# A change to a kernel

A Trainium2 kernel in raw Bass. Each change is traced through the code before it is run; then its result is given, and at the end why.

## The inputs

From the reference program:

~~~python
D_MODEL = 1024
BATCH = 1
SEQ = 256
DEPTH = 1
DEC_BATCH = 8
DEC_SEQ = 1
PAST_LEN = 2048
PAGE_SIZE = 128
N_META = 16
RET_HEADS = 4
RET_DK = 128
RET_DV = 256
RET_QK = RET_HEADS * RET_DK
RET_V = RET_HEADS * RET_DV
CHUNK = 128
LEAD_PAD = (-N_META) % CHUNK
ROPE_BASE = 10000.0
POOL_WINDOWS = (2, 4, 8, 16)
POOL_GROUPS = 4
POOL_GROUP_DIM = D_MODEL // 8
POOL_WIDTH = POOL_GROUPS * POOL_GROUP_DIM
POOL_BUF = max(POOL_WINDOWS) - 1
N_EXPERTS = 32
TOP_K = 4
D_FF = D_MODEL
SWIGLU_LIMIT = 7.0
SWIGLU_ALPHA = 1.702
MOE_BLOCK = 128
EPS = 1e-6
IN_WIDTHS = (RET_QK, RET_QK, RET_V, RET_V, POOL_WIDTH, D_MODEL, D_MODEL)
IN_TOTAL = sum(IN_WIDTHS)
IN_SPLITS = tuple(int(s) for s in np.cumsum(IN_WIDTHS)[:-1])
kernel_name = "gated_retention_pool_moe_step"
_drawn_inputs = setup_inputs
def setup_inputs(seed: int = 0) -> dict:
    key = jax.random.key(seed)
    ks = jax.random.split(key, 24)
    f32 = jnp.float32
    nrm = lambda k, shape, s: jax.random.normal(k, shape, f32) * s
    return {
        "x_prompt": nrm(ks[0], (BATCH, SEQ, D_MODEL), 1.0),
        "x_sample": nrm(ks[1], (DEC_BATCH, DEC_SEQ, D_MODEL), 1.0),
        "state_ret": nrm(ks[2], (DEPTH, DEC_BATCH, RET_HEADS, RET_DK, RET_DV), 0.5),
        "state_pool": nrm(ks[3], (DEPTH, DEC_BATCH, POOL_BUF, POOL_WIDTH), 1.0),
        "meta_tokens": nrm(ks[4], (N_META, D_MODEL), 1.0),
        "norm_mix": 1.0 + nrm(ks[5], (DEPTH, D_MODEL), 0.05),
        "w_in": nrm(ks[6], (DEPTH, D_MODEL, IN_TOTAL), D_MODEL ** -0.5),
        "ret_gn": 1.0 + nrm(ks[7], (DEPTH, RET_V), 0.05),
        "pool_w": nrm(ks[8], (DEPTH, POOL_GROUPS, POOL_GROUP_DIM, POOL_GROUP_DIM), POOL_GROUP_DIM ** -0.5),
        "pool_scale": 1.0 + nrm(ks[9], (DEPTH, POOL_WIDTH), 0.05),
        "w_ret_branch": nrm(ks[10], (DEPTH, RET_V, D_MODEL), RET_V ** -0.5),
        "w_pool_branch": nrm(ks[11], (DEPTH, POOL_WIDTH, D_MODEL), POOL_WIDTH ** -0.5),
        "w_out": nrm(ks[12], (DEPTH, D_MODEL, D_MODEL), D_MODEL ** -0.5),
        "norm_ffn": 1.0 + nrm(ks[13], (DEPTH, D_MODEL), 0.05),
        "w_router": nrm(ks[14], (DEPTH, D_MODEL, N_EXPERTS), D_MODEL ** -0.5),
        "b_router": nrm(ks[15], (DEPTH, N_EXPERTS), 0.01),
        "w_gate_up": nrm(ks[16], (DEPTH, N_EXPERTS, D_MODEL, 2 * D_FF), D_MODEL ** -0.5),
        "b_gate_up": nrm(ks[17], (DEPTH, N_EXPERTS, 2 * D_FF), 0.02),
        "w_down": nrm(ks[18], (DEPTH, N_EXPERTS, D_FF, D_MODEL), D_FF ** -0.5),
        "b_down": nrm(ks[19], (DEPTH, N_EXPERTS, D_MODEL), 0.02),
        "norm_final": 1.0 + nrm(ks[20], (D_MODEL,), 0.05),
    }
def setup_inputs(seed=0):
    import zlib
    import numpy as np
    out = dict(_drawn_inputs(seed))
    spreads = {}
    factors = {'b_gate_up': 5.648, 'b_down': 6.54}
    for name, (base, spread) in spreads.items():
        noise = np.random.default_rng([zlib.crc32(name.encode()), seed]).standard_normal(out[name].shape)
        drawn = base * np.exp(spread * noise) if base else spread * noise
        out[name] = __import__('jax').numpy.asarray(drawn.astype(out[name].dtype))
    for name, factor in factors.items():
        out[name] = (out[name] * factor).astype(out[name].dtype)
    return out
~~~

## The kernel

This version passes the check below. Parts that the changes do not touch are left out, as marked.

~~~python
from contextlib import ExitStack
import numpy as np
import concourse.bass as bass
from concourse import mybir
F32 = mybir.dt.float32
F32R = mybir.dt.float32r
I32 = mybir.dt.int32
U32 = mybir.dt.uint32
ALU = mybir.AluOpType
ACT = mybir.ActivationFunctionType
AX = mybir.AxisListType
P = 128
D = 1024
KD = D // P
NPR, NS, NM = 256, 8, 16
NT = NPR + NS
NA = NT + NM
H, DK, DV = 4, 128, 256
PG = 4
WINDOWS = (2, 4, 8, 16)
PBUF = 15
NE = 32
TOPK = 4
CAP = 64
NPASS = -(-NT // CAP)
NPAIR = NE // 2
ALPHA, LIMIT = 1.702, 7.0
EPS = 1e-6
PAST = 2048
FAR = 4096.0
UNIT = 2048
SLOT = 2 * UNIT
RING = 8
RING_EARLY = 6
KC = KD // 2
HEAD = [(0, "gu", k) for k in range(KC)] + [(1, "gu", k) for k in range(KC)]
DOWN = [(0, "dn", q) for q in range(KC)]
BODY = [(0, "gu", k) for k in range(KC)] + DOWN + [(1, "gu", k) for k in range(KC)]
LAST = HEAD + DOWN + [(1, "dn", q) for q in range(KC)]
PASS = len(HEAD) + (NPAIR - 2) * len(BODY) + len(LAST)
assert PASS % RING == 0 and 2 * len(BODY) % RING == 0 and NPAIR % 2 == 0
ADDS = KD * (NPAIR - 1)
GATHERS = NPAIR + 1
V0, K0, Q0, P0, G0, GA0, GB0 = 0, 8, 12, 16, 20, 28, 36
PROJ = [*range(8, 16), *range(4, 8), *range(0, 4), *range(24, 28), *range(16, 24), *range(28, 36), *range(36, 44)]
N_IN = len(PROJ)
T_POOL, T_YB, T_YA, T_OUT, T_END = 44, 48, 56, 64, 72
AUX_BANKS = {}
AUX_AFTER = {n: [] for n in range(-1, T_END)}
def _aux(after, name, banks):
    AUX_BANKS[name] = banks
    AUX_AFTER[after].append(name)
# ... lines 53 to 71 left out
AUX = [a for n in range(-1, T_END) for a in AUX_AFTER[n]]
AUX_AT = {a: i for i, a in enumerate(AUX)}
def bank_owner(i):
    last = 0
    for j in range(i):
        if set(AUX_BANKS[AUX[j]]) & set(AUX_BANKS[AUX[i]]):
            last = j + 1
    return last
CHUNKS = ([("in", n) for n in range(0, N_IN, 2)] + [("pb", c) for c in range(2)]
          + [("ret", c) for c in range(4)] + [("out", c) for c in range(4)])
MIX_SLOTS = 4
C_PB = N_IN // 2
C_RET, C_OUT = C_PB + 2, C_PB + 6
def last_tile(i):
    kind, c = CHUNKS[i]
    return {"in": c + 1, "pb": T_YB + 4 * c + 3, "ret": T_YA + 2 * c + 1, "out": T_OUT + 2 * c + 1}[kind]
ROOT_AFTER = {21: 0, 23: 1, 34: 2}
CONST = {}
_o = 0
for _n, _w in (("ident", 128), ("eps", 4), ("before", 128), ("ones", 128), ("iota", CAP), ("experts", NE), ("passes", 8),
               ("cos", NA), ("sin", NA), ("mask", H * P), ("q_dec", H * P), ("k_dec", H), ("meta_dec", 1),
               ("of_row", NS)):
    CONST[_n] = (_o, _w)
    _o += _w
N_CONST = _o + (-_o) % 4
EARLY = CONST["before"][0]
N_KEPT = CONST["cos"][0]
def constants():
    c = np.zeros((P, N_CONST), np.float32)
    def put(name, v):
        o, w = CONST[name]
        c[:, o:o + w] = v
# ... lines 104 to 118 left out
    put("mask", np.concatenate(mask, 1))
    put("q_dec", np.concatenate([np.exp((i + 1) * g[h]) for h in range(H)])[None])
    put("k_dec", np.exp((P - 1 - i)[:, None] * g[None]))
    meta, of_row = np.zeros((P, 1), np.float32), np.zeros((P, NS), np.float32)
    for h in range(H):
        meta[32 * h + NS:32 * h + NS + NM, 0] = np.exp((NM - 1 - np.arange(NM, dtype=np.float32)) * g[h])
        of_row[32 * h:32 * h + NS] = np.eye(NS)
    put("meta_dec", meta)
    put("of_row", of_row)
    put("eps", EPS)
    return c
def log_decay():
    return np.log1p(-np.exp2(np.float32(-5.0) - np.arange(H, dtype=np.float32))).astype(np.float32)
CHUNK_DEC = [float(np.exp(np.float32(P) * g)) for g in log_decay()]
STEP_DEC = [float(np.exp(g)) for g in log_decay()]
def build(nc, ins, outs):
    x_prompt, x_sample, state_ret, state_pool, meta = (
        ins[n] for n in ("x_prompt", "x_sample", "state_ret", "state_pool", "meta_tokens"))
    y_prompt, y_sample, ret_prompt, pool_prompt, ret_sample, pool_sample = outs
    with ExitStack() as ctx:
        def sem(name):
            return ctx.enter_context(nc.semaphore(name))
        mixer_only = ExitStack()
        def sb(name, n, dt=F32, where=ctx):
            return where.enter_context(nc.sbuf_tensor(name, [P, n], dt))
        def msb(name, n):
            return sb(name, n, F32, mixer_only)
        ring = sb("ring", RING_EARLY * SLOT)
        def slot(s):
            if s < RING_EARLY:
                return ring[:, s * SLOT:(s + 1) * SLOT]
            return late_ring[:, (s - RING_EARLY) * SLOT:(s - RING_EARLY + 1) * SLOT]
        def unit(u):
            return ring[:, u * UNIT:(u + 1) * UNIT]
        early = [4 * UNIT]
        def in_ring(n):
            o = early[0]
            early[0] += n
            assert early[0] <= 8 * UNIT
            return ring[:, o:o + n]
        state_s = in_ring(4 * H * DV).rearrange("p (s h v) -> p s h v", s=4, h=H)
        k_only = in_ring(2 * DK).rearrange("p (s d) -> p s d", s=2)
        rope_x = in_ring(2 * NA).rearrange("p (s t) -> p s t", s=2)
        rope_y = in_ring(2 * NA).rearrange("p (s t) -> p s t", s=2)
# ... lines 163 to 168 left out
        consts = sb("consts", N_KEPT)
        def const(name):
            o, w = CONST[name]
            return consts[:, o:o + w] if o < N_KEPT else mix_consts[:, o - N_KEPT:o - N_KEPT + w]
        ident, ones = const("ident"), const("ones")
        z_T = sb("z_T", KD * NT).rearrange("p (k t) -> p k t", k=KD)
        y_T = z_T
# ... lines 176 to 200 left out
        mix_consts = msb("mix_consts", N_CONST - N_KEPT)
# ... lines 202 to 222 left out
        ret_s = rs.rearrange("p (s h v) -> p s h v", s=2, h=H)
        sc = msb("sc", 2 * H * P)
        scores = sc.rearrange("p (c h i) -> p c h i", c=2, h=H)
        qd_all = msb("qd", 2 * H * P)
        qd = qd_all.rearrange("p (c h i) -> p c h i", c=2, h=H)
        match = qd_all[:, 0:3 * TOPK * NE].rearrange("p (t j e) -> p t j e", t=3, j=TOPK)
        pool_w = msb("pool_w", PG * P).rearrange("p (g e) -> p g e", g=PG)
        w_router = msb("w_router", KD * NE).rearrange("p (k e) -> p k e", k=KD)
        b_router = msb("b_router", NE)
        squares = qk[:, D:2 * D]
        squares_last, squares_sum = (sc[:, a:a + 3 * P] for a in (0, 3 * P))
        both_squares = sc[:, 0:6 * P]
        mixer_only.close()
        late_ring = sb("late_ring", (RING - RING_EARLY) * SLOT)
        x_T = sb("x_T", KD * P).rearrange("p (k j c) -> p k j c", k=KD, j=2)
        act_T = sb("act_T", 2 * KD * CAP).rearrange("p (j k c) -> p j k c", j=2, k=KD)
        h_raw = sb("h_raw", 2 * D).rearrange("p (j f) -> p j f", j=2)
        hg, hu, hs = (sb(n, KD * CAP).rearrange("p (m c) -> p m c", m=KD) for n in ("hg", "hu", "hs"))
        out_hi, out_lo = sb("out_hi", D, F32R), sb("out_lo", D, F32R)
# ... lines 242 to 254 left out
        psum = ctx.enter_context(nc.psum_tensor("psum", [P, 8, 512], F32))
        def banks(a, n=1):
            return psum[:, a:a + n].rearrange("p b c -> p (b c)")
        def y_tok(t):
            return banks((0, 2, 6)[t], 2)
        Y_HALVES = [(n, t) for n in range(2) for t in (0, 1, 2)]
# ... lines 261 to 272 left out
        tile_done, act_took, dve_took = sem("tile_done"), sem("act_took"), sem("dve_took")
        aux_done, aux_took, roped = sem("aux_done"), sem("aux_took"), sem("roped")
        pooled_ready, k_only_ready, k_meta_ready, few_cleared = (
            sem(n) for n in ("pooled_ready", "k_only_ready", "k_meta_ready", "few_cleared"))
        outer_read, o_s_ready, ret_out = sem("outer_read"), sem("o_s_ready"), sem("ret_out")
        spread_ready, spread_rooted = sem("spread_ready"), sem("spread_rooted")
        zeroed = sem("zeroed")
        y_squared, y_turned, xn_ready, router_ready, totals_done = (
            sem(n) for n in ("y_squared", "y_turned", "xn_ready", "router_ready", "totals_done"))
        squares_summed = sem("squares_summed")
        logits_done, neg_ready, exp_ready, chosen_ready, placed, passes_ready, place_ready = (
            sem(n) for n in ("logits_done", "neg_ready", "exp_ready", "chosen_ready", "placed", "passes_ready",
                             "place_ready"))
        dve_step, act_step, pool_step = sem("dve_step"), sem("act_step"), sem("pool_step")
        used, half_done = sem("used"), sem("half_done")
        one_hot_ready, pair_hot_ready, gated_ready, gathered, x_ready = (
            sem(n) for n in ("one_hot_ready", "pair_hot_ready", "gated_ready", "gathered", "x_ready"))
        raw_ready, hidden_turned, hidden_took, silu_ready, act_ready = (
            sem(n) for n in ("raw_ready", "hidden_turned", "hidden_took", "silu_ready", "act_ready"))
        gate_biased, gate_clipped, up_clipped = sem("gate_biased"), sem("gate_clipped"), sem("up_clipped")
# ... lines 293 to 303 left out
            def __init__(self, eng, s):
                self.eng, self.s, self.n, self.base = eng, s, 0, 0
            def __call__(self, ins):
                self.n += 1
                ins.then_inc(self.s, 1)
                return ins
            def wait(self):
                self.eng.wait_ge(self.s, self.n + self.base)
        def wait_taken(eng, n):
            if n < T_YB:
                eng.wait_ge(act_took, n + 1)
            else:
                eng.wait_ge(dve_took, n - T_YB + 1)
        TILES = ((0, P), (P, P), (2 * P, NS))
        gu_w = ins["w_gate_up"].rearrange("l e (k p i) f -> (l e) p k (i f)", p=P, i=2)
        dn_w = ins["w_down"].rearrange("l e (k p i) f -> (l e) p k (i f)", p=P, i=2)
        def chunk_slot(chunks, c, b=0):
            return (c if chunks is HEAD else len(HEAD) + b * len(BODY) + c) % RING
        def chunk_number(r, chunks, p, c):
            if chunks is HEAD:
                return PASS * r + c
            return PASS * r + len(BODY) * (p - 1) + len(HEAD) + c
        def counts(chunks, n, s, b=0):
            return sum(32 if chunks[c][1] == "dn" else 16 for c in range(n) if chunk_slot(chunks, c, b) == s)
        def chunk_there(r, chunks, p, c, b=0):
            s = chunk_slot(chunks, c, b)
            head, first, second, final = (counts(chunk, len(chunk), s, i) for chunk, i in (
                (HEAD, 0), (BODY, 0), (BODY, 1), (LAST, 0)))
            half = (first + second) // 2
            whole = (head + half * (NPAIR - 2) + final) * r
            if chunks is HEAD:
                return whole + counts(HEAD, c + 1, s)
            return whole + head + half * (p - b - 1) + first * b + counts(chunks, c + 1, s, b)
        def load_chunk(sp, chunks, p, c, b=0):
# ... lines 338 to 349 left out
            else:
                for f in range(2):
                    for i in range(2):
                        o = i * UNIT + f * D
                        src = dn_w[bass.ds(e + i, 1), :, k, f * D:(f + 1) * D].rearrange("a p f -> p (a f)")
                        sp.dma_start(slot(s)[:, o:o + D], src).then_inc(last_in if f else expert_in[s], 16)
        block = ctx.enter_context(nc.Block())
        @block.sync
        def _(sp):
# ... lines 359 to 397 left out
            for i in range(C_PB, len(CHUNKS)):
                mix_chunk(i)
            sp.wait_ge(dve_took, T_OUT - T_YB)
            for s in range(RING_EARLY, RING):
                load_chunk(sp, HEAD, None, s)
# ... lines 403 to 405 left out
            def stream(r, chunks, p, b=0):
                for c in range(len(chunks)):
                    sp.wait_ge(used, chunk_number(r, chunks, p, c) - RING + 1)
                    load_chunk(sp, chunks, p, c, b)
# ... lines 410 to 431 left out
        def _(pool):
# ... lines 433 to 452 left out
            def only_k(b):
                if b >= 2:
                    pool.wait_ge(aux_done, AUX_AT[("outer", b - 2)] + 1)
                nc.gpsimd.tensor_scalar(k_only[:, b % 2], k_few, const("of_row")[:, b:b + 1], None,
                                        ALU.mult).then_inc(k_only_ready, 1)
            pool.wait_ge(consts_in, 32)
            pool.wait_ge(aux_took, AUX_AT[("k", 3)] + 1)
            nc.gpsimd.tensor_scalar(k_meta, k_few, const("meta_dec"), None, ALU.mult).then_inc(k_meta_ready, 1)
            only_k(0)
            only_k(1)
            n = NM + NPR
            for g, w in enumerate(WINDOWS):
                pool.wait_ge(act_took, P0 + g + 1)
                src, lag = p_ext[:, g], 1
                for i in range(g + 1):
# ... lines 468 to 483 left out
            nc.gpsimd.tensor_tensor(w_router, w_router, norm_ffn.rearrange("p (k e) -> p k e", e=1).broadcast_to(
                [P, KD, NE]), ALU.mult).then_inc(router_ready, 1)
            pool.wait_ge(aux_took, AUX_AT[("o", 1)] + 1)
            nc.gpsimd.memset(both_squares, 0.0).then_inc(zeroed, 1)
# ... lines 488 to 512 left out
        def _(pe):
            mm = pe.matmul
            def aux(a):
# ... lines 516 to 561 left out
                elif kind == "o":
                    c = a[1]
                    before = ("s_meta",) if c == 0 else ("s_next", 0)
                    pe.wait_ge(aux_took, max(AUX_AT[("score", c)], AUX_AT[before]) + 1)
                    for h in range(H):
                        o = banks(bank, 2)[:, h * DV:(h + 1) * DV]
                        mm(o, scores[:, c, h], v_tok[:, c, h * DV:(h + 1) * DV], start=True, stop=False)
                        last = mm(o, qd[:, c, h], ret_s[:, c, h], start=False, stop=True)
                elif kind == "ptok":
                    pe.wait_ge(act_took, P0 + PG)
                    for g in range(PG):
                        pe.transpose(banks(bank)[0:PBUF, g * P:(g + 1) * P], p_ext[:, g, NM + NPR - PBUF:], ident)
# ... lines 574 to 587 left out
                    for t in range(2):
                        last = pe.transpose(banks(bank)[:, t * P:(t + 1) * P], normed[:, t, j * P:(j + 1) * P], ident)
                last.then_inc(aux_done, 1)
            def read_state(b):
                pe.wait_ge(aux_took, AUX_AT[("outer", b)] + 1)
                for h in range(H):
                    last = mm(psum[32 * h:32 * h + 32, 3, 0:DV], q_only[:, h, b], state_s[:, b % 4, h], start=b == 0,
                              stop=b == NS - 1)
                last.then_inc(outer_read, 1)
            def add_logits(d):
                pe.wait_ge(dve_took, T_OUT + d - T_YB + 1)
                for t in (0, 2, 1):
                    c0, n = TILES[t]
                    last = mm(psum[0:n, 3, t * NE:(t + 1) * NE], y_T[:, d, c0:c0 + n], w_router[:, d],
                              start=d == 0 and t == 0, stop=False)
                if d == KD - 1:
                    last.then_inc(logits_done, 1)
            def add_squares(of, final):
                for t in range(3):
                    last = mm(psum[:, 3, 3 * NE + t:3 * NE + t + 1], of[:, t * P:(t + 1) * P], ones[:, 0:1], start=False,
                              stop=final and t == 2)
                return last
            pe.wait_ge(ident_in, 16)
            for t in range(3):
                pe.wait_ge(x_in[t], 32 if t == 2 else 16)
                for k in range(KD):
                    last = pe.transpose(psum[:, k, t * P:(t + 1) * P], tok[:, t, k * P:(k + 1) * P], ident)
# ... lines 615 to 617 left out
            pe.wait_ge(kept, 2)
            pe.transpose(psum[:, 1, 0:28], rows[0:28, 0:P], ident[0:28, 0:28]).then_inc(params_turned, 1)
            pe.wait_ge(rstd_ready, 1)
            for t, n in enumerate((P, P, NS + NM)):
                last = mm(psum[:, 0, t * P:t * P + n], rstd[:, t:t + 1].broadcast_to([P, P]), ident[:, 0:n], start=True,
                          stop=True)
            last.then_inc(rstd_turned, 1)
            for n in range(T_END):
                if n >= 3:
                    wait_taken(pe, n - 3)
                o = psum[:, n % 3]
                if n < N_IN:
                    i, width = n // 2, (NA if n < G0 else NT)
                    w = unit(8 + i % MIX_SLOTS).rearrange("p (k n) -> p k n", k=KD)
                    cols = (n % 2) * P
                    x, nk = u_T, KD
                elif n < T_YB:
                    width, nk = NT, 1
                    if n == T_POOL:
                        pe.wait_ge(misc_in, 3 * 16)
                    g = n - T_POOL
                    pe.wait_ge(pooled_ready, g + 1)
                    mm(o[:, 0:NT], pool_w[:, g], pooled[:, g], start=True, stop=True).then_inc(tile_done, 1)
                    continue
                elif n < T_YA:
# ... lines 643 to 645 left out
                    if d == 0:
                        pe.wait_ge(act_took, T_YB)
                else:
                    d = n - (T_YA if n < T_OUT else T_OUT)
# ... lines 650 to 655 left out
                    if n == T_OUT:
                        pe.wait_ge(dve_took, T_OUT - T_YB)
                pe.wait_ge(wmix_in[i % MIX_SLOTS], 16 * (i // MIX_SLOTS + 1))
                if n == 0:
                    pe.wait_ge(rstd_row_ready, 1)
                if n == 1:
                    pe.wait_ge(params_ready, 1)
                    pe.wait_ge(kept, KD)
                for k in range(nk):
                    if n == 0:
                        pe.wait_ge(u_ready, k + 1)
                    last = mm(o[:, 0:width], w[:, k, cols:cols + P], x[:, k, 0:width], start=k == 0, stop=k == nk - 1)
                    if n > T_OUT and k == nk // 2 - 1:
                        if n == T_OUT + 1:
                            pe.wait_ge(router_ready, 1)
                        add_logits(n - T_OUT - 1)
                last.then_inc(tile_done, 1)
                for a in AUX_AFTER[n]:
                    aux(a)
                if 25 <= n < 25 + NS:
                    read_state(n - 25)
            pe.wait_ge(y_squared, KD - 1)
            add_squares(squares_sum, False)
            add_logits(KD - 1)
            pe.wait_ge(y_squared, KD)
            add_squares(squares_last, True).then_inc(squares_summed, 1)
            for t, (c0, n) in enumerate(TILES):
                for d in range(KD):
                    last = pe.transpose(banks((4, 6, 0)[t], 2)[0:n, d * P:(d + 1) * P], y_T[:, d, c0:c0 + n], ident)
                last.then_inc(y_turned, 1)
            def keep_busy(bank, n):
                for i in range(n):
                    mm(psum[:, bank, 0:NT], ident, y_T[:, i], start=True, stop=True)
# ... lines 689 to 692 left out
            mm(psum[:, 2, NE:3 * NE].rearrange("p (t e) -> p t e", t=2), ones, chosen[:, 0:1].broadcast_to([P, 2, NE]),
               start=False, stop=False)
            mm(psum[:, 2, 2 * NE:3 * NE], ones, chosen[:, 1], start=False, stop=True).then_inc(placed, 1)
            keep_busy(3, 1)
            def count_tokens():
                for t in range(3):
                    last = mm(psum[:, 3, 0:NE], ones, chosen[:, t], start=t == 0, stop=t == 2)
                last.then_inc(totals_done, 1)
# ... lines 701 to 720 left out
            def down_rows(s, hidden, q, f, n):
                for j in range(2):
                    w = slot(s)[:, j * UNIT + f * D + n * 512:j * UNIT + f * D + (n + 1) * 512]
                    last = mm(psum[j * CAP:(j + 1) * CAP, 4 + n], hidden[:, j, 2 * q + f], w, start=q == 0 and f == 0,
                              stop=q == KC - 1 and f == 1)
                if q == KC - 1 and f == 1 and n == 0:
                    last.then_inc(down_half, 1)
                return last
            def use_down(r, chunks, p, c, b=0):
                q = chunks[c][2]
                s = chunk_slot(chunks, c, b)
                pe.wait_ge(expert_in[s], chunk_there(r, chunks, p, c, b))
                order = [(f, n) for n in range(2) for f in range(2)] if q == KC - 1 else [(f, n) for f in range(2)
                                                                                          for n in range(2)]
                for f, n in order:
                    last = down_rows(s, act_T, q, f, n)
                last.then_inc(used, 1)
# ... lines 738 to 756 left out
            def turn_hidden(r, p, j):
                for m in range(KD):
                    if m % 4 == 0:
                        pe.wait_ge(raw_ready, 2 * NE * r + 4 * p + 2 * j + 1 + m // 4)
                    f0 = m // 2 * 2 * P + m % 2
                    last = pe.transpose(psum[:, 6 + m // 4, (m % 4) * P:(m % 4 + 1) * P],
                                        h_raw[:, j, f0:f0 - m % 2 + 2 * P:2], ident)
                last.then_inc(hidden_turned, 1)
            def gather(r, g, half, bank):
                if half == 0:
                    pe.wait_ge(one_hot_ready, GATHERS * r + g + 1)
                for k in range(4 * half, 4 * half + 4):
                    d0 = k // 2 * 2 * P + k % 2
                    for t in range(3):
                        last = mm(psum[:, bank + half, (k % 4) * P:(k % 4 + 1) * P],
                                  normed[:, t, d0:d0 - k % 2 + 2 * P:2],
                                  one_hot[:, t].rearrange("p j c -> p (j c)"), start=t == 0, stop=t == 2)
                last.then_inc(gathered, 1)
            def turn_gates(r):
                pe.wait_ge(gates_ready, r + 1)
                for t, (c0, n) in enumerate(TILES):
                    last = pe.transpose(psum[0:NE, 3, c0:c0 + n], gates[0:n, t], ident[0:n, 0:n])
                last.then_inc(gates_turned, 1)
            def turn_gated(r, p, bank):
                pe.wait_ge(gated_ready, NPAIR * r + p + 1)
                for t in range(3):
                    last = pe.transpose(psum[:, bank, t * P:(t + 1) * P], gated[:, t].rearrange("p j c -> p (j c)"), ident)
                last.then_inc(gated_turned, 1)
            def scatter(r, s, tiles, bias=False):
                for d in tiles:
                    if d >= 2:
                        pe.wait_ge(y_added, ADDS * r + KD * s + d)
                    o, c = psum[:, 6 + d % 2, 0:NT], slice(d * P, (d + 1) * P)
                    if bias:
                        mm(o, b_dn[0:NE, c], g_b[0:NE, :], start=True, stop=True).then_inc(scattered, 1)
                    else:
                        mm(o, out_hi[:, c], hot_T[:, :], start=True, stop=False)
                        mm(o, out_lo[:, c], hot_T[:, :], start=False, stop=True).then_inc(scattered, 1)
            def turn_y(t):
                c0, n = TILES[t]
                for d in range(KD):
                    mm(y_tok(t)[0:n, d * P:(d + 1) * P], y_T[:, d, c0:c0 + n], ident, start=d % 4 == 0, stop=False,
                       is_transpose=True)
            def top_up(n, t, hot, final):
                c0, rows_n = TILES[t]
                o, c = y_tok(t)[0:rows_n, n * 512:(n + 1) * 512], slice(n * 512, (n + 1) * 512)
                mm(o, hot[:, c0:c0 + rows_n], out_hi[:, c], start=False, stop=False)
                return mm(o, hot[:, c0:c0 + rows_n], out_lo[:, c], start=False, stop=final)
            def y_back(past):
                pe.wait_ge(y_kept, 3 * past + 3)
                for d in range(KD):
                    if d >= 2:
                        pe.wait_ge(y_restored, KD * past + d - 1)
                    for t, (c0, n) in enumerate(TILES):
                        last = pe.transpose(psum[:, 4 + d % 2, c0:c0 + n], y_rows[t][0:n, d * P:(d + 1) * P], ident[0:n, 0:n])
                    last.then_inc(y_returned, 1)
            def load_passes():
                pe.wait_ge(passes_ready, 1)
                return pe.value_load(passes_i[0:1, 0:1], min_val=1, max_val=NPASS)
# ... lines 816 to 923 left out
            for n, t in Y_HALVES:
                if t == 0:
                    pe.wait_ge(out_split, 2 * NPAIR * passes + n)
                top_up(n, t, hot_last, True).then_inc(y_full, 1)
        @block.scalar
        def _(act_e):
            step = Steps(act_e, act_step)
            A = nc.scalar.activation
# ... lines 932 to 936 left out
            for t in range(3):
                act_e.wait_ge(x_in[t], 32 if t == 2 else 16)
                A(squares, tok[:, t], ACT.Square, accum_out=sumsq[:, t:t + 1]).then_inc(sq_done, 1)
                act_e.wait_ge(sq_done, t + 1)
            act_e.wait_ge(ident_in, 16)
            A(rms, sumsq[:, 0:3], ACT.Sqrt, bias=const("eps")[:, 0:1], scale=1.0 / D).then_inc(rms_done, 1)
            for k in range(KD):
                act_e.wait_ge(x_turned, k + 1)
                nc.scalar.copy(x_kept[:, k], psum[:, k, 0:NA]).then_inc(kept, 1)
            for n in range(T_YB):
                act_e.wait_ge(tile_done, n + 1)
                ps = psum[:, n % 3]
                if n < K0:
                    if n >= 2:
                        act_e.wait_ge(aux_done, AUX_AT[("v", n - 2)] + 1)
                    last = nc.scalar.copy(v_T[:, n % 2], ps[:, 0:NA])
                elif n < P0:
                    j = n - K0
                    if j >= 2:
                        act_e.wait_ge(roped, j - 1)
                    nc.scalar.copy(rope_y[0:64, j % 2], ps[64:128, 0:NA])
                    nc.scalar.copy(rope_y[64:128, j % 2], ps[0:64, 0:NA])
                    last = nc.scalar.copy(rope_x[:, j % 2], ps[:, 0:NA])
                elif n < G0:
                    g = n - P0
                    nc.scalar.copy(p_ext[:, g, 0:NM], ps[:, NT:NA])
                    nc.scalar.copy(p_s[:, g], ps[:, NPR:NT])
                    last = nc.scalar.copy(p_ext[:, g, NM:], ps[:, 0:NPR])
                elif n < GA0:
                    last = A(z_T[:, n - G0], ps[:, 0:NT], ACT.Silu)
                elif n < GB0:
                    if n == GA0:
# ... lines 969 to 976 left out
                    last = A(pooled[:, g], ps[:, 0:NT], ACT.Copy, scale=pool_scale[:, g:g + 1])
                last.then_inc(act_took, 1)
                if n in ROOT_AFTER:
                    i = ROOT_AFTER[n]
                    heads = 1 if i == 2 else H
                    act_e.wait_ge(spread_ready, i + 1)
                    A(spread[:, 0:heads], moments[:, 0:heads, 1], ACT.Sqrt, bias=const("eps")[:, 0:1]).then_inc(
                        spread_rooted, 1)
            A(small[:, 1:2], small[:, 0:1], ACT.Sqrt)
            act_e.wait_ge(squares_summed, 1)
            A(rms, psum[:, 3, 3 * NE:3 * NE + 3], ACT.Sqrt, bias=const("eps")[:, 0:1], scale=1.0 / D).then_inc(rms_done, 1)
            act_e.wait_ge(zeroed, 6)
            act_e.wait_ge(rstd_ready, 2)
            for t, (_, n) in enumerate(TILES):
                act_e.wait_ge(y_turned, t + 1)
                A(normed[0:n, t], banks((4, 6, 0)[t], 2)[0:n], ACT.Copy, scale=rstd[0:n, t:t + 1]).then_inc(xn_ready, 1)
            def exponents():
                act_e.wait_ge(neg_ready, 1)
                for t, (_, n) in enumerate(TILES):
                    A(expd[0:n, t], logits[0:n, t], ACT.Exp, bias=neg_top[0:n, t:t + 1]).then_inc(exp_ready, 1)
                A(sumsq[0:1, 0:1], sumsq[0:1, 0:1], ACT.Silu).then_inc(out_split, 1)
            def take_hidden(r, p, j, last):
                act_e.wait_ge(half_done, NE * r + 2 * p + j + 1)
                nc.scalar.copy(h_raw[:, j, 0:512], psum[:, 2 * j]).then_inc(raw_ready, 1)
                act_e.wait_ge(used, last + 1)
                nc.scalar.copy(h_raw[:, j, 512:D], psum[:, 2 * j + 1]).then_inc(raw_ready, 1)
            def silu(r, p, j):
                act_e.wait_ge(gate_clipped, NE * r + 2 * p + j + 1)
                A(hs[:, :, :], hg[:, :, :], ACT.Silu, scale=ALPHA).then_inc(silu_ready, 1)
            def take_gates(r, p, bank, gate):
                act_e.wait_ge(gated_turned, NPAIR * r + p + 1)
                A(g_T[:, :], psum[:, bank, 0:NT], ACT.Copy, accum_out=gate).then_inc(g_T_ready, 1)
            def take_down(r, p, last, gate):
                act_e.wait_ge(down_half, NPAIR * r + p + 1)
                act_e.wait_ge(g_T_ready, NPAIR * r + p + 1)
                A(out_hi[:, 0:512], psum[:, 4], ACT.Copy, scale=gate).then_inc(out_ready, 1)
                act_e.wait_ge(used, last + 1)
                A(out_hi[:, 512:D], psum[:, 5], ACT.Copy, scale=gate).then_inc(out_ready, 1)
            def load_passes():
                act_e.wait_ge(passes_ready, 1)
                return act_e.value_load(passes_i[0:1, 0:1], min_val=1, max_val=NPASS)
            def one_pass(r, known=None):
                if known is None:
                    exponents()
                act_e.wait_ge(gates_turned, r + 1)
                nc.scalar.copy(g_b[0:NE, :], psum[0:NE, 3, 0:NT]).then_inc(g_b_ready, 1)
                take_hidden(r, 0, 0, chunk_number(r, HEAD, 0, KC - 1))
                silu(r, 0, 0)
# ... lines 1025 to 1047 left out
            with act_e.If(passes > 1):
                with act_e.Fori(0, NPASS - 1) as past:
                    r = past + 1
                    with act_e.If(passes > r):
                        act_e.wait_ge(y_whole, r)
                        for t, (_, n) in enumerate(TILES):
                            nc.scalar.copy(y_rows[t][0:n], y_tok(t)[0:n]).then_inc(y_kept, 1)
                        one_pass(r, passes)
            for i, (n, t) in enumerate(Y_HALVES):
# ... lines 1057 to 1061 left out
            act_e.wait_ge(y_summed, 1)
            A(rms, y_sum, ACT.Sqrt, bias=const("eps")[:, 0:1], scale=1.0 / D).then_inc(y_rms, 1)
            act_e.wait_ge(y_weighted, 4)
            act_e.wait_ge(y_rstd, 1)
# ... lines 1066 to 1071 left out
        def _(dve):
            V = nc.vector
            step = Steps(dve, dve_step)
            def aux(a):
# ... lines 1076 to 1135 left out
                last.then_inc(aux_took, 1)
            def group_norm(i, ps, heads):
                for h in range(heads):
                    step(V.bn_stats(stats[:, h], ps[:, h * DV:(h + 1) * DV]))
# ... lines 1140 to 1154 left out
            dve.wait_ge(rstd_turned, 1)
            V.tensor_copy(rstd_row, psum[:, 0, 0:NA]).then_inc(rstd_row_ready, 1)
            dve.wait_ge(rstd_row_ready, 1)
            for k in range(KD):
                dve.wait_ge(kept, k + 1)
                V.scalar_tensor_tensor(u_T[:, k], x_kept[:, k], norm_mix[:, k:k + 1], rstd_row, ALU.mult,
                                       ALU.mult).then_inc(u_ready, 1)
            for n in range(T_OUT):
                if K0 <= n < P0:
                    j = n - K0
                    dve.wait_ge(act_took, n + 1)
                    if j == 0:
                        dve.wait_ge(consts_in, 32)
                    s = DK ** -0.5 if j < H else 1.0
                    x, y = rope_x[:, j % 2], rope_y[:, j % 2]
                    step(V.scalar_tensor_tensor(x, x, s, const("cos"), ALU.mult, ALU.mult))
                    step(V.scalar_tensor_tensor(y, y, s, const("sin"), ALU.mult, ALU.mult))
                    step.wait()
                    if j < H:
                        V.tensor_tensor(k_T[:, j], x, y, ALU.add).then_inc(roped, 1)
                    else:
                        h = j - H
                        if h == 0:
                            dve.wait_ge(few_cleared, 2)
                        own = q_only[:, h].rearrange("p b c -> p (b c)")[:, 0:33 * NS - 32:33]
                        step(V.tensor_tensor(own, x[:, NPR:NT], y[:, NPR:NT], ALU.add))
# ... lines 1181 to 1183 left out
                elif T_YB <= n < T_YA:
                    d = n - T_YB
                    dve.wait_ge(tile_done, n + 1)
                    dve.wait_ge(act_took, N_IN)
                    V.tensor_tensor(gate_b[:, d], psum[:, n % 3, 0:NT], gate_b[:, d], ALU.mult).then_inc(dve_took, 1)
                elif T_YA <= n:
                    d = n - T_YA
                    dve.wait_ge(tile_done, n + 1)
                    if d == 0:
                        dve.wait_ge(dve_took, T_YA - T_YB)
                    step(V.tensor_tensor(gate_a[:, d], psum[:, n % 3, 0:NT], gate_a[:, d], ALU.mult))
                    step.wait()
                    V.tensor_tensor(gate_a[:, d], gate_a[:, d], gate_b[:, d], ALU.add).then_inc(dve_took, 1)
                for a in AUX_AFTER[n]:
                    aux(a)
# ... lines 1199 to 1201 left out
            for n in range(T_OUT, T_END):
                d = n - T_OUT
                dve.wait_ge(tile_done, n + 1)
                if d == 0:
                    dve.wait_ge(zeroed, 6)
                V.tensor_tensor(y_T[:, d], psum[:, n % 3, 0:NT], x_kept[:, d, 0:NT], ALU.add).then_inc(dve_took, 1)
                dve.wait_ge(dve_took, n - T_YB + 1)
                if 0 < d < KD - 1:
                    step(V.tensor_tensor(squares_last[:, 0:NT], y_T[:, d], y_T[:, d], ALU.mult))
# ... lines 1211 to 1213 left out
                else:
                    V.tensor_tensor((squares_last if d else squares_sum)[:, 0:NT], y_T[:, d], y_T[:, d], ALU.mult).then_inc(y_squared, 1)
            dve.wait_ge(rms_done, 2)
            V.reciprocal(rstd, rms).then_inc(rstd_ready, 1)
            dve.wait_ge(rstd_ready, 2)
            dve.wait_ge(logits_done, 1)
            for t, (_, n) in enumerate(TILES):
                step(V.scalar_tensor_tensor(logits[0:n, t], psum[0:n, 3, t * NE:(t + 1) * NE], rstd[0:n, t:t + 1],
# ... lines 1222 to 1247 left out
            iota = const("iota").rearrange("p (t j c) -> p t j c", t=1, j=1).broadcast_to([P, 3, 2, CAP])
            def same_place(out, c0):
                return V.tensor_tensor(out, iota, place[:, :, bass.ds(c0, 2)].rearrange(
                    "p t (j c) -> p t j c", c=1).broadcast_to([P, 3, 2, CAP]), ALU.is_equal)
            def choose_first():
                V.tensor_tensor(one_hot[:, :, 1], iota[:, :, 0], place[:, :, 1:2].broadcast_to([P, 3, CAP]),
                                ALU.is_equal).then_inc(one_hot_ready, 1)
            def take_x(r, g, bank):
                for half in range(2):
                    k = slice(4 * half, 4 * half + 4)
                    dve.wait_ge(gathered, 2 * GATHERS * r + 2 * g + 1 + half)
                    V.tensor_tensor(x_T[:, k].rearrange("p k j c -> p k (j c)"),
                                    psum[:, bank + half].rearrange("p (k c) -> p k c", k=4),
                                    ffn_pairs[:, k].rearrange("p (k c) -> p k c", c=1).broadcast_to([P, 4, P]),
                                    ALU.mult).then_inc(x_ready, 1)
            def take_last_x(r):
                for half in range(2):
                    k = slice(4 * half, 4 * half + 4)
                    dve.wait_ge(gathered, 2 * GATHERS * r + 2 * NPAIR + 1 + half)
                    V.tensor_tensor(x_T[:, k, 0], psum[:, 2 + half].rearrange("p (k j c) -> p k j c", k=4, j=2)[:, :, 0],
                                    ffn_pairs[:, k].rearrange("p (k c) -> p k c", c=1).broadcast_to([P, 4, CAP]),
                                    ALU.mult).then_inc(x_ready, 1)
            def take_first_x(r):
                for half in range(2):
                    k = slice(4 * half, 4 * half + 4)
                    dve.wait_ge(gathered, 2 * GATHERS * r + 1 + half)
                    V.tensor_tensor(x_T[:, k, 1], psum[:, 4 + half].rearrange("p (k j c) -> p k j c", k=4, j=2)[:, :, 1],
                                    ffn_pairs[:, k].rearrange("p (k c) -> p k c", c=1).broadcast_to([P, 4, CAP]),
                                    ALU.mult).then_inc(x_ready, 1)
# ... lines 1277 to 1286 left out
            step(V.tensor_scalar(beyond, const("passes")[0:1], most, None, ALU.is_lt))
# ... lines 1288 to 1307 left out
            def bias(e, m0):
                return b_gu[:, bass.ds(e, 1), m0:m0 + KD].rearrange("p a (m c) -> p (a m) c", c=1).broadcast_to(
                    [P, KD, CAP])
            def choose(r, g):
                dve.wait_ge(gathered, 2 * GATHERS * r + 2 * g)
                same_place(one_hot, 2 * g).then_inc(one_hot_ready, 1)
            def take_down(r, p, gate):
                for n in range(2):
                    c = slice(n * 512, (n + 1) * 512)
                    dve.wait_ge(out_ready, 2 * NPAIR * r + 2 * p + 1 + n)
                    V.scalar_tensor_tensor(out_lo[:, c], psum[:, 4 + n], gate, out_hi[:, c].bitcast(F32), ALU.mult,
                                           ALU.subtract).then_inc(out_split, 1)
            def take_hot(r, p, hot):
                dve.wait_ge(g_T_ready, NPAIR * r + p + 1)
                V.tensor_scalar(hot[:, :], g_T[:, :], 0.0, None, ALU.is_gt).then_inc(hot_ready, 1)
            def gate_pair(r, p):
                same_place(pair_hot, 2 * p + 1).then_inc(pair_hot_ready, 1)
                dve.wait_ge(pair_hot_ready, NPAIR * r + p + 1)
                V.tensor_tensor(gated, pair_hot, gates_s[:, :, bass.ds(2 * p, 2)].rearrange(
                    "p t (j c) -> p t j c", c=1).broadcast_to([P, 3, 2, CAP]), ALU.mult).then_inc(gated_ready, 1)
            def before_silu(r, p, j):
                e, n = 2 * p + j, NE * r + 2 * p + j
                turned = banks(6, 2).rearrange("p (m s c) -> p m s c", m=KD, s=2)
                dve.wait_ge(hidden_turned, n + 1)
                V.tensor_tensor(hg, turned[:, :, 0], bias(e, 0), ALU.add).then_inc(gate_biased, 1)
                V.tensor_tensor(hu, turned[:, :, 1], bias(e, KD), ALU.add).then_inc(hidden_took, 1)
                dve.wait_ge(gate_biased, n + 1)
                V.tensor_scalar(hg, hg, LIMIT, None, ALU.min).then_inc(gate_clipped, 1)
                dve.wait_ge(hidden_took, n + 1)
                V.tensor_scalar(hu, hu, LIMIT, -LIMIT, ALU.min, ALU.max).then_inc(up_clipped, 1)
            def after_silu(r, p, j, hidden):
                n = NE * r + 2 * p + j
                dve.wait_ge(up_clipped, n + 1)
                dve.wait_ge(silu_ready, n + 1)
                V.scalar_tensor_tensor(hidden[:, j], hu, 1.0, hs, ALU.add, ALU.mult).then_inc(act_ready, 1)
            def add_scattered(r, n):
                for d in range(KD):
                    dve.wait_ge(scattered, ADDS * r + KD * n + d + 1)
                    V.tensor_tensor(y_T[:, d], y_T[:, d], psum[:, 6 + d % 2, 0:NT], ALU.add).then_inc(y_added, 1)
            def load_passes():
                dve.wait_ge(passes_ready, 1)
                return dve.value_load(passes_i[0:1, 0:1], min_val=1, max_val=NPASS)
# ... lines 1350 to 1418 left out
_INS = ["x_prompt", "x_sample", "state_ret", "state_pool", "meta_tokens", "norm_mix", "w_in", "ret_gn", "pool_w",
        "pool_scale", "w_ret_branch", "w_pool_branch", "w_out", "norm_ffn", "w_router", "b_router", "w_gate_up",
        "b_gate_up", "w_down", "b_down", "norm_final"]
_OUTS = [(1, NPR, D), (NS, 1, D), (1, 1, H, DK, DV), (1, 1, PBUF, PG * P), (1, NS, H, DK, DV), (1, NS, PBUF, PG * P)]
def kernel(**inputs):
    import numpy as _np
    import concourse.bacc as _bacc
    from concourse.bass_utils import run_bass_kernel_spmd as _run
    nc = _bacc.Bacc("TRN2", target_bir_lowering=False, num_devices=1)
    arrays = {f"in_{n}": _np.ascontiguousarray(inputs[n]) for n in _INS}
    arrays["in_consts"] = constants()
    ins = {n[3:]: nc.dram_tensor(n, a.shape, F32, kind="ExternalInput").ap() for n, a in arrays.items()}
    outs = [nc.dram_tensor(f"out_{i}", s, F32, kind="ExternalOutput").ap() for i, s in enumerate(_OUTS)]
    build(nc, ins, outs)
    r = _run(nc, [arrays], core_ids=[0])
    return tuple(r.results[0][f"out_{i}"] for i in range(len(_OUTS)))
~~~

## The check

Each version is built for the chip and then run in the instruction-level simulator with its race detector on. The run must end, and the outputs must be finite and agree with the reference within bounds. A version can fail by a data race, a semaphore race, a deadlock, NaN or inf, wrong values, a read of memory that it has not written, or a refusal by the build. The simulator fills memory that was never written with NaN and refuses most reads of bytes that still belong to an earlier tile.

## Change 1, to the kernel above

~~~diff
--- before.py
+++ after.py
@@ -88,7 +88,7 @@
 ROOT_AFTER = {21: 0, 23: 1, 34: 2}
 CONST = {}
 _o = 0
-for _n, _w in (("ident", 128), ("eps", 4), ("before", 128), ("ones", 128), ("iota", CAP), ("experts", NE), ("passes", 8),
+for _n, _w in (("ident", 128), ("eps", 4), ("before", 128), ("ones", 128), ("iota", CAP), ("experts", NE), ("passes", 8), ("fold", NE),
                ("cos", NA), ("sin", NA), ("mask", H * P), ("q_dec", H * P), ("k_dec", H), ("meta_dec", 1),
                ("of_row", NS)):
     CONST[_n] = (_o, _w)
@@ -125,6 +125,7 @@
         of_row[32 * h:32 * h + NS] = np.eye(NS)
     put("meta_dec", meta)
     put("of_row", of_row)
+    put("fold", np.tile(np.eye(NE), (P // NE, 1)))
     put("eps", EPS)
     return c
 def log_decay():
@@ -229,6 +230,7 @@
         pool_w = msb("pool_w", PG * P).rearrange("p (g e) -> p g e", g=PG)
         w_router = msb("w_router", KD * NE).rearrange("p (k e) -> p k e", k=KD)
         b_router = msb("b_router", NE)
+        logit_parts = msb("logit_parts", NT)
         squares = qk[:, D:2 * D]
         squares_last, squares_sum = (sc[:, a:a + 3 * P] for a in (0, 3 * P))
         both_squares = sc[:, 0:6 * P]
@@ -280,6 +282,7 @@
         y_squared, y_turned, xn_ready, router_ready, totals_done = (
             sem(n) for n in ("y_squared", "y_turned", "xn_ready", "router_ready", "totals_done"))
         squares_summed = sem("squares_summed")
+        parts_done, parts_took = sem("parts_done"), sem("parts_took")
         logits_done, neg_ready, exp_ready, chosen_ready, placed, passes_ready, place_ready = (
             sem(n) for n in ("logits_done", "neg_ready", "exp_ready", "chosen_ready", "placed", "passes_ready",
                              "place_ready"))
@@ -594,14 +597,26 @@
                     last = mm(psum[32 * h:32 * h + 32, 3, 0:DV], q_only[:, h, b], state_s[:, b % 4, h], start=b == 0,
                               stop=b == NS - 1)
                 last.then_inc(outer_read, 1)
-            def add_logits(d):
+            def add_parts(blocks):
+                pe.wait_ge(dve_took, T_OUT + blocks[-1] - T_YB + 1)
+                for d in blocks:
+                    g = d % 4
+                    last = mm(psum[NE * g:NE * (g + 1), 7, 0:NT], w_router[:, d], y_T[:, d], start=d < 4,
+                              stop=d >= 3)
+                return last
+            def fold_parts():
+                pe.wait_ge(parts_took, 1)
+                for t in (0, 2, 1):
+                    c0, n = TILES[t]
+                    mm(psum[0:n, 3, t * NE:(t + 1) * NE], logit_parts[:, c0:c0 + n], const("fold"), start=t == 0, stop=False)
+            def add_last_logits():
+                d = KD - 1
                 pe.wait_ge(dve_took, T_OUT + d - T_YB + 1)
                 for t in (0, 2, 1):
                     c0, n = TILES[t]
-                    last = mm(psum[0:n, 3, t * NE:(t + 1) * NE], y_T[:, d, c0:c0 + n], w_router[:, d],
-                              start=d == 0 and t == 0, stop=False)
-                if d == KD - 1:
-                    last.then_inc(logits_done, 1)
+                    last = mm(psum[0:n, 3, t * NE:(t + 1) * NE], y_T[:, d, c0:c0 + n], w_router[:, d], start=False,
+                              stop=False)
+                last.then_inc(logits_done, 1)
             def add_squares(of, final):
                 for t in range(3):
                     last = mm(psum[:, 3, 3 * NE + t:3 * NE + t + 1], of[:, t * P:(t + 1) * P], ones[:, 0:1], start=False,
@@ -627,7 +642,7 @@
                     wait_taken(pe, n - 3)
                 o = psum[:, n % 3]
                 if n < N_IN:
-                    i, width = n // 2, (NA if n < G0 else NT)
+                    i, width = n // 2, (NA if n < Q0 or P0 <= n < G0 else NT)
                     w = unit(8 + i % MIX_SLOTS).rearrange("p (k n) -> p k n", k=KD)
                     cols = (n % 2) * P
                     x, nk = u_T, KD
@@ -665,18 +680,20 @@
                     if n == 0:
                         pe.wait_ge(u_ready, k + 1)
                     last = mm(o[:, 0:width], w[:, k, cols:cols + P], x[:, k, 0:width], start=k == 0, stop=k == nk - 1)
-                    if n > T_OUT and k == nk // 2 - 1:
-                        if n == T_OUT + 1:
-                            pe.wait_ge(router_ready, 1)
-                        add_logits(n - T_OUT - 1)
+                    if n == T_OUT + 4 and k == nk // 2 - 1:
+                        pe.wait_ge(router_ready, 1)
+                        add_parts((0, 1, 2, 3))
+                    if n == T_OUT + 7 and k == nk // 2 - 1:
+                        add_parts((4, 5, 6)).then_inc(parts_done, 1)
                 last.then_inc(tile_done, 1)
                 for a in AUX_AFTER[n]:
                     aux(a)
                 if 25 <= n < 25 + NS:
                     read_state(n - 25)
+            fold_parts()
             pe.wait_ge(y_squared, KD - 1)
             add_squares(squares_sum, False)
-            add_logits(KD - 1)
+            add_last_logits()
             pe.wait_ge(y_squared, KD)
             add_squares(squares_last, True).then_inc(squares_summed, 1)
             for t, (c0, n) in enumerate(TILES):
@@ -954,9 +971,10 @@
                     j = n - K0
                     if j >= 2:
                         act_e.wait_ge(roped, j - 1)
-                    nc.scalar.copy(rope_y[0:64, j % 2], ps[64:128, 0:NA])
-                    nc.scalar.copy(rope_y[64:128, j % 2], ps[0:64, 0:NA])
-                    last = nc.scalar.copy(rope_x[:, j % 2], ps[:, 0:NA])
+                    w = NA if n < Q0 else NT
+                    nc.scalar.copy(rope_y[0:64, j % 2, 0:w], ps[64:128, 0:w])
+                    nc.scalar.copy(rope_y[64:128, j % 2, 0:w], ps[0:64, 0:w])
+                    last = nc.scalar.copy(rope_x[:, j % 2, 0:w], ps[:, 0:w])
                 elif n < G0:
                     g = n - P0
                     nc.scalar.copy(p_ext[:, g, 0:NM], ps[:, NT:NA])
@@ -983,6 +1001,8 @@
                     A(spread[:, 0:heads], moments[:, 0:heads, 1], ACT.Sqrt, bias=const("eps")[:, 0:1]).then_inc(
                         spread_rooted, 1)
             A(small[:, 1:2], small[:, 0:1], ACT.Sqrt)
+            act_e.wait_ge(parts_done, 1)
+            nc.scalar.copy(logit_parts[:, :], psum[:, 7, 0:NT]).then_inc(parts_took, 1)
             act_e.wait_ge(squares_summed, 1)
             A(rms, psum[:, 3, 3 * NE:3 * NE + 3], ACT.Sqrt, bias=const("eps")[:, 0:1], scale=1.0 / D).then_inc(rms_done, 1)
             act_e.wait_ge(zeroed, 6)
@@ -1166,9 +1186,10 @@
                     if j == 0:
                         dve.wait_ge(consts_in, 32)
                     s = DK ** -0.5 if j < H else 1.0
-                    x, y = rope_x[:, j % 2], rope_y[:, j % 2]
-                    step(V.scalar_tensor_tensor(x, x, s, const("cos"), ALU.mult, ALU.mult))
-                    step(V.scalar_tensor_tensor(y, y, s, const("sin"), ALU.mult, ALU.mult))
+                    w = NA if j < H else NT
+                    x, y = rope_x[:, j % 2, 0:w], rope_y[:, j % 2, 0:w]
+                    step(V.scalar_tensor_tensor(x, x, s, const("cos")[:, 0:w], ALU.mult, ALU.mult))
+                    step(V.scalar_tensor_tensor(y, y, s, const("sin")[:, 0:w], ALU.mult, ALU.mult))
                     step.wait()
                     if j < H:
                         V.tensor_tensor(k_T[:, j], x, y, ALU.add).then_inc(roped, 1)
~~~

### Trace

1. Hunks in order.
   - `CONST` gains `fold`, 32 columns, before `cos`. `constants()` fills it.
   - `logit_parts` is a new `msb` of NT = 264 floats after `b_router`.
   - New semaphores are `parts_done` and `parts_took`.
   - `add_logits` becomes `add_parts` (bank 7, four 32-partition strips), `fold_parts` (bank 3) and `add_last_logits`.
   - Query tiles n = 12..15 shrink from NA = 280 to NT = 264 columns on PE, ACT and DVE.
   - The PE call sites move to `T_OUT + 4` and `T_OUT + 7`, with `fold_parts()` after the loop.
   - ACT gains a copy of bank 7 into `logit_parts`.

2. Constants. The widths before `fold` are 128+4+128+128+64+32+8 = 492, so `fold` sits at 492..523 and `N_KEPT` becomes 524. The old total was 492+1597 = 2089, padded to 2092; the new one is 2121, padded to 2124. `mix_consts` stays at 1600 columns, and every offset follows from `CONST`. `np.tile(np.eye(NE), (P // NE, 1))` is 128 by 32, which matches the slot. `const("fold")` chooses `consts`, since 492 < 524.

3. Are those bytes loaded before PE reads them? DVE executes `dve.wait_ge(consts_in, 32)` at j = 0, long before `dve_took` reaches the values that PE awaits in `add_parts`. PE therefore follows the load through DVE. The DMA ranges themselves are left out; the names `EARLY` and `N_KEPT` are derived, so they move with the table.

4. Partial products. For d = 0, `mm(psum[0:32, 7, 0:264], w_router[:, 0], y_T[:, 0])` has a stationary of 128 by 32 and a moving operand of 128 by 264, giving 32 by 264 fp32, 1056 bytes, within a bank. d = 1, 2, 3 go to partitions 32, 64, 96. d = 4, 5, 6 return to 0, 32, 64 with `start=False`. Does a start of d = 1 clear the bits of d = 0? The Trainium skill's PSUM page says a starting matmul clears the bank only on the quadrants it writes, so four strips are independent. `stop=d >= 3` ends strip 3 at d = 3 and strips 0..2 at d = 4..6. Each strip has one start and one stop, and all 128 partitions are written.

5. Is bank 7 free at `T_OUT + 4`? The aux bank table is left out. `add_parts((0,1,2,3))` waits for `dve_took` at `T_OUT + 3 - T_YB + 1`, which is DVE's addition for d = 3. DVE's aux takes come earlier in its program, inside `range(T_OUT)`, and the printed DVE loop over `T_OUT..T_END` has none. VectorE is strict FIFO by the TensorE page, and each aux take of a bank precedes that increment. PE's own aux for n below `T_OUT` are also earlier. An aux placed after `T_OUT` would have no taker in that printed loop. No printed access conflicts.

6. Interleaving with the output tile. At n = `T_OUT + 4`, k = 3, the open group is in bank n % 3, never 7. `add_parts` has its own `last`, so the outer `last` still comes from k = 7 and `tile_done` stays on the tile. `router_ready` is awaited before the first read of `w_router`; the later reads follow it on the same queue.

7. Deadlock question at n = `T_OUT + 7`. The call waits for DVE's d = 6, which needs `tile_done` of `T_OUT + 6`, issued before. `parts_done` goes up to 1 on the d = 6 matmul. ACT, past its `range(T_YB)` loop, waits for it, copies, and raises `parts_took`. PE finishes the tile and then waits in `fold_parts`. ACT needs nothing later from PE for that copy, so no cycle exists. Each new semaphore has a single increment and a single waiting place.

8. Does `parts_done` on d = 6 cover d = 0..5? The TensorE page states that matmuls complete in program order, so yes. ACT reads bank 7 while PE writes banks 0..2 only, a different bank. The next PE writes to bank 7 are the `y_turned` transposes for t = 1 in `banks(6, 2)`, issued after `pe.wait_ge(parts_took, 1)`. No collision or overwrite arises there.

9. Fold. For t = 0, `logit_parts[:, 0:128]` as stationary and `fold` 128 by 32 as moving gives 128 by 32: row token, column e = sum over g of part 32g+e. That is the sum of d = 0..6. t = 2 has 8 rows and t = 1 has 128. The first, t = 0, has start and covers all quadrants, so the later two find clear bits and overwrite. `add_squares(squares_sum, False)` then follows into columns 96..98, also clear, and `add_last_logits` accumulates d = 7 on columns 0..95 without start. `squares_last` closes it. The final logits equal the former sum, reassociated in fp32. Bank 3's previous writer, `read_state`, ended far earlier, and the old code restarted this bank even sooner.

10. `logits_done` is raised by the last d = 7 matmul, which follows the fold. The DVE wait of 1 is met once. ACT's `rms` read waits for `squares_summed`, after all of it.

11. Lifetime of `logit_parts`. It belongs to `mixer_only`, whose space is reused by `late_ring`, `x_T`, `act_T` and others. It lies after `b_router`, beyond `w_router`, which itself lives to d = 7 while slots 6 and 7 load into `late_ring`. Writers of `x_T`, `h_raw`, `hg` and `out_hi` run after routing, hence after `logits_done`. The allocations of lines 242 to 254, the Pool clears and lines 403 to 405 are left out; an early write there over the new tail cannot be excluded or shown. Growth is 1184 bytes per partition and no total can be formed.

12. Narrow queries. For n = 12, PE writes columns 0..263, and ACT reads `0:w` with w = 264 because n ≥ Q0. DVE has j = 4, w = 264, so `x`, `y`, `cos` and `sin` all have 264 columns. `own` uses `NPR:NT` = 256..263, inside. For n = 11, j = 3, all three stay at 280, and `k_T[:, j]` receives full width. Pool tiles n = 16..19 keep NA through `P0 <= n < G0`. The query lines 1181 to 1183 are left out; meta columns of queries have no printed reader.

13. Legality: ACT's copy is PSUM to SBUF fp32 of 128 by 264. The narrow matmul output starts at 0/32/64/96, as the TensorE page requires. The copy needs no special table, since cheap functions are in every set.

14. Weighing. No printed line leads to a fault. The riskiest access is the reuse of bank 7, closed on one side by the `dve_took` wait in `add_parts` and on the other by `pe.wait_ge(parts_took, 1)`. The remaining doubt is the unseen reuse of the mixer tail. The forecast is a pass.

Verdict before the run: it passes the check (chance of passing: 80 in 100).

### Result

The version passed the check. It also gave the right result on a Trainium2 chip.

## Why change 1 passed

A near version failed with a data race:

~~~text
RaceCondition: Single-core race (core 0)
READ(mix_consts) without proper synchronization with prior op WRITE(late_ring) that updates expert_in7 to 16, but this READ only waited on expert_in7 >= 0. The prior op is SDMA packets on HWDGE queue of SP (qSPDynamicHW) engines 0,1,2,3,4,5,6,7,8,9,10,11,12,13,14,15 (#43 on engine 0).
Prior Instruction I-131 :  SP DMACopy out=[dt.float32@late_ring_set+4096:[[8192, 128], [1, 4096]]] in=[dt.float32@in_w_gate_up_set+3670016:[[4096, 128], [1, 4096]]] queue=qSPDynamicHW mode=Copy oob_is_err=True cce_op=AluOpType.bypass single_packet=False ant_dge_precooked=True  update:S[expert_in7]+=16
[cut]
~~~

From that version to this one:

~~~diff
--- before.py
+++ after.py
@@ -89,7 +89,7 @@
 CONST = {}
 _o = 0
-for _n, _w in (("ident", 128), ("eps", 4), ("before", 128), ("ones", 128), ("iota", CAP), ("experts", NE), ("passes", 8),
+for _n, _w in (("ident", 128), ("eps", 4), ("before", 128), ("ones", 128), ("iota", CAP), ("experts", NE), ("passes", 8), ("fold", NE),
                ("cos", NA), ("sin", NA), ("mask", H * P), ("q_dec", H * P), ("k_dec", H), ("meta_dec", 1),
-               ("of_row", NS), ("fold", NE)):
+               ("of_row", NS)):
     CONST[_n] = (_o, _w)
     _o += _w
~~~

The change could most easily break through the lifetime of the `fold` table. `fold_parts` reads `const("fold")` after the last output tile. SP starts loading the late ring slots once `sp.wait_ge(dve_took, T_OUT - T_YB)` holds, before any output tile has been taken. `late_ring` is allocated after `mixer_only.close()`, so it can reuse the bytes of `mix_consts`.

`const` chooses the buffer by offset: `consts[:, o:o + w] if o < N_KEPT else mix_consts[...]`, with `N_KEPT = CONST["cos"][0]`. The passing version lists `("fold", NE)` before `"cos"`. Its offset is 492 and `N_KEPT` is 524, so the table lies in `consts`, which stays allocated under `ctx`.

The near version listed it after `"of_row"`, at offset 2089 with `N_KEPT` 492, so in `mix_consts`. The message names a READ of `mix_consts` against I-131, a gate/up load into `late_ring` column 4096, which is slot 7, with `expert_in7` only waited on at 0. The reading instruction is cut; it is likely a `fold_parts` matmul. The only differing lines are the placement in `CONST`.

The deciding rule comes from the code: a constant read after the late slots start loading must lie below `N_KEPT`. The message confirms the overlap.

The trace in hindsight. The forecast was right. Step 2 decided it by placing `fold` at 492, below an `N_KEPT` of 524, and so in `consts`. It used this as an addressing fact only; neither it nor step 14 linked it to the `late_ring` reuse, and step 11 asked the lifetime question only of `logit_parts`. No step is stated falsely. Recounted: 492, 2089, 2092, 2121, 2124, 1600 and 1184 bytes all hold.

Steps 3, 5, 11 and 12 rested partly on left-out lines: the constant loads, the aux banks, the allocations and Pool clears, and the query lines. The pass settles those doubts for the simulated run: no race on bank 7 or on `logit_parts`, and no unwritten read by the narrow queries. The correct chip result agrees.

To carry over. When a new constant is read late in a kernel that overlays phase buffers, check which buffer its table position selects. Then compare its last read with the wait that releases the first DMA into the overlay.
